# A change to a kernel

A Trainium2 kernel in raw Bass. Each change is traced through the code before it is run; then its result is given, and at the end why.

## The inputs

From the reference program:

~~~python
D_MODEL = 1024
BATCH = 1
SEQ = 1024
DEPTH = 2
DEC_BATCH = 8
DEC_SEQ = 1
PAST_LEN = 4096
PAGE_SIZE = 128
N_AB = (DEPTH + 1) // 2
N_C = DEPTH // 2
SB_HEADS = 8
SB_HEAD_DIM = 64
SB_WIDTH = SB_HEADS * SB_HEAD_DIM
SB_BLOCK = 128
SB_LOGIT_BIAS_INIT = -8.0
GDN_HEADS = 4
GDN_DK = 128
GDN_DV = 128
GDN_WIDTH = GDN_HEADS * GDN_DV
GDN_CONV_DIM = GDN_HEADS * (2 * GDN_DK + GDN_DV)
CONV_W = 4
GDN_CHUNK = 64
AB_SIZES = (SB_WIDTH, SB_WIDTH, SB_WIDTH, SB_WIDTH, GDN_CONV_DIM, GDN_WIDTH, GDN_HEADS, GDN_HEADS)
AB_IN = 4 * SB_WIDTH + GDN_CONV_DIM + GDN_WIDTH + 2 * GDN_HEADS
AB_OUT = SB_WIDTH + GDN_WIDTH
RET_HEADS = 4
RET_DK = D_MODEL // RET_HEADS
RET_DV = 2 * D_MODEL // RET_HEADS
RET_WIDTH = RET_HEADS * RET_DV
RET_CHUNK = 128
ROPE_BASE = 10000.0
C_SIZES = (RET_HEADS * RET_DK, RET_HEADS * RET_DK, RET_WIDTH, RET_WIDTH)
C_IN = 2 * RET_HEADS * RET_DK + 2 * RET_WIDTH
MEM_LEN = 256
XA_HEADS = 4
XA_HEAD_DIM = D_MODEL // XA_HEADS
NORM_EPS = 1e-6
~~~

The reference program's inputs, by name, type and shape:

~~~text
x_prompt: float32 [1, 1024, 1024]
x_sample: float32 [8, 1, 1024]
mem_prompt: float32 [1, 256, 1024]
cache_sb_k: float32 [1, 320, 128, 8, 64]
cache_sb_v: float32 [1, 320, 128, 8, 64]
state_gdn: float32 [1, 8, 4, 128, 128]
state_gdn_conv: float32 [1, 8, 3, 1536]
state_ret: float32 [1, 8, 4, 256, 512]
cache_mem_k: float32 [2, 8, 256, 4, 256]
cache_mem_v: float32 [2, 8, 256, 4, 256]
page_table: int32 [8, 32]
norm_mix_g: float32 [2, 1024]
norm_xa_g: float32 [2, 1024]
w_in_ab: float32 [1, 1024, 4104]
sb_logit_bias: float32 [1, 8]
conv_w_gdn: float32 [1, 4, 1536]
gdn_a_log: float32 [1, 4]
gdn_dt_bias: float32 [1, 4]
gdn_norm_g: float32 [1, 128]
w_out_ab: float32 [1, 1024, 1024]
w_in_c: float32 [1, 1024, 6144]
ret_norm_g: float32 [1, 512]
w_out_c: float32 [1, 2048, 1024]
xa_wq: float32 [2, 1024, 1024]
xa_wk: float32 [2, 1024, 1024]
xa_wv: float32 [2, 1024, 1024]
xa_wo: float32 [2, 1024, 1024]
norm_final_g: float32 [1024]
~~~

## The kernel

This version passes the check below. Parts that the changes do not touch are left out, as marked.

~~~python
import concourse.bass as bass
import numpy as np
from concourse import mybir
from contextlib import ExitStack
D = 1024
T = 1024
S = 8
NT = T + S
MEM = 256
PAST_PAGES = 32
PAGE = 128
N_PHYS = 320
SBH, SBD = 8, 64
GH = 4
XH, XD = 4, 256
RH = 4
KT = D // 128
NCH = 3
CH = NT // NCH
CHUNK = 128
# ... lines 21 to 23 left out
GDN_SCALE = 128 ** -0.5
AB_Q, AB_K, AB_GATES, AB_V, AB_QKV = 0, 4, 8, 9, 13
AB_Z = 25
AB_GZ = 29
AB_TILES = 33
C_Q, C_K, C_V, C_PLAIN, C_Z, C_TILES = 0, 8, 16, 32, 32, 48
# ... lines 30 to 36 stand in the diff
CONST_W = _at
def constants():
    c = np.zeros((128, CONST_W), np.float32)
    p = np.arange(128)[:, None]
    f = np.arange(128)[None, :]
    def put(name, value):
        a, b = CONST[name]
        c[:value.shape[0], a:b] = value
# ... lines 45 to 47 left out
    put("neg_tri", -(p >= f).astype(np.float32))
    put("tri", (p <= f).astype(np.float32))
    put("strict_up", (p < f).astype(np.float32))
    lv = []
    for n in range(7):
        b = 1 << n
        lv.append(((p // (2 * b) == f // (2 * b)) & (p // b % 2 == 1) & (f // b % 2 == 0)).astype(np.float32))
# ... lines 55 to 62 stand in the diff
def rope_tables():
    inv = np.float32(10000.0) ** (-np.arange(128, dtype=np.float32) / np.float32(128))
    pos = np.concatenate([np.arange(T), np.full(S, PAST_PAGES * PAGE)]).astype(np.float32)
    ang = inv.astype(np.float32)[:, None] * pos[None, :]
    return np.stack([np.cos(ang), np.sin(ang)], axis=1).astype(np.float32)
RETC_W = 128 + 128 + 3
def retention_tables():
# ... lines 70 to 72 left out
    scale = np.float32(XD ** -0.5)
# ... lines 74 to 81 left out
class Kit:
    used = ()
    def semaphore(self, name):
        s = self.nc.alloc_semaphore(name)
        self.used = (*self.used, s)
        return s
    def recycle(self, most=100):
# ... lines 89 to 101 left out
def loop(eng, n, body):
    body(0, True)
    if n > 1:
        with eng.Fori(1, n) as i:
            body(i, False)
def dram_tile(ap, t):
    return ap[bass.ds(t, 1)].rearrange("o p n -> (o p) n")
def linear(k, w, w0, n_tiles, hi, lo, tokens, n_chunks, func=None, out=None, out0=0, resid=None):
# ... lines 110 to 112 left out
    with ExitStack() as ctx:
        def sb(name, shape, dt=f32):
            return ctx.enter_context(nc.sbuf_tensor(k.name(name), shape, dt))
        def sem(name):
            return [k.semaphore(k.name(f"{name}{u}")) for u in range(2)]
# ... lines 118 to 121 left out
        loaded, hi_done, lo_done = sem("w_loaded"), sem("w_hi_done"), sem("w_lo_done")
        mm_done, evac_done, stored = sem("mm_done"), sem("evac_done"), sem("stored")
        ps = k.ps
        def acc(u):
            return ps[:, 3 * u:3 * u + n_chunks, 0:ch]
        block = ctx.enter_context(nc.Block())
        @block.sync
        def _(sp):
            def store(i, u):
                sp.wait_ge(evac_done[u], i + 1)
                sp.dma_start(dram_tile(out, out0 + 2 * i + u), stage[:, u, :]).then_inc(stored[u], 16)
# ... lines 133 to 163 left out
                def body(i, first, us):
                    for u in us:
                        hi_of(i, first, (u,))
                        split_lo(dve, i, u, first)
# ... lines 168 to 180 left out
            def _(act):
                seq(act, n_tiles, split_hi(act, act.copy))
            @block.gpsimd
            def _(pool):
                def body(i, first, us):
                    for u in us:
                        split_lo(pool, i, u, first)
                seq(pool, n_tiles, body)
# ... lines 189 to 217 left out
        def sb(name, shape):
            return ctx.enter_context(nc.sbuf_tensor(k.name(name), shape, f32))
        def sem(name):
            return k.semaphore(k.name(name))
# ... lines 222 to 225 left out
        y_done, hi_done, lo_done, stored = sem("y_done"), sem("hi_done"), sem("lo_done"), [sem("st0"), sem("st1")]
        x, ps, ones = k.x, k.ps, k.c("ones")
        block = ctx.enter_context(nc.Block())
# ... lines 229 to 279 left out
def load_split(k, src, src0, hi, lo, tokens):
# ... lines 281 to 283 left out
    with ExitStack() as ctx:
        y = ctx.enter_context(nc.sbuf_tensor(k.name("in_raw"), [128, SLOTS, tokens], f32))
        loaded = [k.semaphore(k.name(f"loaded{u}")) for u in range(SLOTS)]
        hi_done = k.semaphore(k.name("hi_done"))
        lo_done = k.semaphore(k.name("lo_done"))
        block = ctx.enter_context(nc.Block())
        @block.sync
        def _(sp):
            for kt in range(KT):
                if kt >= SLOTS:
                    sp.wait_ge(lo_done, kt - SLOTS + 1)
                sp.dma_start(y[:, kt % SLOTS, :], src[src0 + kt]).then_inc(loaded[kt % SLOTS], 16)
        @block.scalar
        def _(act):
            for kt in range(KT):
                act.wait_ge(loaded[kt % SLOTS], 16 * (kt // SLOTS + 1))
                act.copy(hi[:, kt, :], y[:, kt % SLOTS, :]).then_inc(hi_done, 1)
# ... lines 301 to 309 left out
    nc, ALU, AF, f32, f32r, ps = k.nc, k.ALU, k.AF, k.f32, k.f32r, k.ps
# ... lines 311 to 321 left out
        _, c, i = SB_STEPS[t % NS]
# ... lines 323 to 326 left out
        def sb(name, shape, dt=f32):
            return ctx.enter_context(nc.sbuf_tensor(k.name(name), shape, dt))
        def sem(name):
            return k.semaphore(k.name(name))
# ... lines 331 to 334 left out
        vt, gate, gated = sb("v_t", [128, T]), sb("gate", [128, T]), sb("gated", [128, T])
# ... lines 336 to 346 left out
        bias_in, v_in, gate_in, tables_done, vt_done, vnext_done, vtok_done = (
            sem(x) for x in ("bias_in", "v_in", "gate_in", "tables", "vt_done", "vnext", "vtok_done"))
        z_done, zc_done, e_done, l_done, sp_done, hi_done, lo_done = (
            sem(x) for x in ("z", "zc", "e", "l", "sp", "sp_hi", "sp_lo"))
        acc_done, sum_done, a_done, av_done, og_done, stored, zeroed = (
            sem(x) for x in ("acc", "sum", "a", "av", "og", "stored", "zeroed"))
        block = ctx.enter_context(nc.Block())
# ... lines 354 to 365 left out
            def store(p):
                sp.dma_start(dram_tile(og, p)[:, 0:T], gated[:, :]).then_inc(stored, 16)
# ... lines 368 to 502 left out
            def values(p):
                dve.wait_ge(vnext_done, 2 * p + 2)
                dve.wait_ge(av_done, NS * p)
                dve.tensor_copy(vtok[:, :, :], vnext[:, :, :]).then_inc(vtok_done, 1)
# ... lines 507 to 542 left out
            def values(p, half, bank, dst):
                act.wait_ge(vt_done, 2 * p + half + 1)
                act.copy(dst[:, 4 * half:4 * half + 4].rearrange("p t n -> p (t n)"), ps[:, bank, :]).then_inc(vnext_done, 1)
# ... lines 546 to 619 left out
    nc, ALU, AF, f32, f32r, ps = k.nc, k.ALU, k.AF, k.f32, k.f32r, k.ps
# ... lines 621 to 627 left out
        def sb(name, shape, dt=f32):
            return ctx.enter_context(nc.sbuf_tensor(k.name(name), shape, dt))
        def sem(name):
            return k.semaphore(k.name(name))
# ... lines 632 to 635 left out
        pt = sb("page_table", [1, S * NP], mybir.dt.int32)
        qs, gate = sb("qs", [128, 4, S]), sb("gate", [128, 4, S])
# ... lines 638 to 640 left out
        prod = sb("prod", [128, G * 512])
# ... lines 642 to 644 left out
        om = sb("masked", [128, 512])
        osT, gated = sb("osT", [128, 4, S]), sb("gated", [128, 4, S])
        loaded = [sem(f"w_loaded{n}") for n in range(NPOS)]
        hi_done, lo_done, mm_done, evac_done = sem("w_hi"), sem("w_lo"), sem("mm"), sem("evac")
        stored = [sem(f"w_stored{n}") for n in range(5)]
# ... lines 650 to 653 left out
        k_in, v_in = [sem("k_in0"), sem("k_in1")], [sem("v_in0"), sem("v_in1")]
        block = ctx.enter_context(nc.Block())
# ... lines 656 to 766 left out
                dve.tensor_tensor(om[:, :], ps[:, OB, :], k.c("sb_diag"), ALU.mult).then_inc(om_done, 1)
# ... lines 768 to 911 left out
        def sb(name, shape):
            return ctx.enter_context(nc.sbuf_tensor(k.name(name), shape, f32))
        def sem(name):
            return [k.semaphore(k.name(f"{name}{u}")) for u in range(2)]
# ... lines 916 to 922 left out
        loaded, chain, y_done, act_done, tail_done, stored = (
            sem(n) for n in ("loaded", "chain", "y", "silu", "tail", "stored"))
        zeroed = k.semaphore(k.name("zeroed"))
        block = ctx.enter_context(nc.Block())
# ... lines 927 to 954 left out
        def _(pool):
            pool.memset(x[:, :, 0:3], 0.0).then_inc(zeroed, 1)
# ... lines 957 to 992 left out
    nc, ALU, AF, f32, ps = k.nc, k.ALU, k.AF, k.f32, k.ps
    N = GH
    with ExitStack() as ctx:
        def sb(name, shape):
            return ctx.enter_context(nc.sbuf_tensor(k.name(name), shape, f32))
        def sem(name):
            return [k.semaphore(k.name(f"{name}{u}")) for u in range(2)]
        x, sq, r, y = (sb(n, [128, 2, NT]) for n in ("l2_x", "l2_sq", "l2_r", "l2_y"))
        loaded, sq_done, ss_done, log_done, r_done, y_done, stored = (
            sem(n) for n in ("loaded", "sq", "ss", "log", "r", "y", "stored"))
        block = ctx.enter_context(nc.Block())
# ... lines 1004 to 1058 left out
    nc, ALU, AF, f32, ps = k.nc, k.ALU, k.AF, k.f32, k.ps
# ... lines 1060 to 1062 left out
        def sb(name, shape):
            return ctx.enter_context(nc.sbuf_tensor(k.name(name), shape, f32))
# ... lines 1065 to 1075 left out
    nc, ALU, AF, f32, ps = k.nc, k.ALU, k.AF, k.f32, k.ps
    NG, NTT = NCK * GH, NCK + 1
    with ExitStack() as ctx:
        def sb(name, shape):
            return ctx.enter_context(nc.sbuf_tensor(k.name(name), shape, f32))
        def sem(name):
            return k.semaphore(k.name(name))
# ... lines 1083 to 1092 left out
            sem(n) for n in ("loaded", "zeroed", "transposed", "gt", "x", "clip", "e", "u", "ru", "rest", "rest2",
                             "ln", "log1p", "sp", "al", "g", "sums", "row", "row_copied", "c0", "c1", "c2", "c3",
                             "c1b", "beta", "eg", "sel", "sel_sum", "gs"))
        block = ctx.enter_context(nc.Block())
        rows = lambda v: v[:, None, :].broadcast_to((128, NTT, GH))
        flat = lambda v: v[:, 0:NCK, :].rearrange("p t h -> p (t h)")
        @block.sync
        def _(sp):
            sp.dma_start(raw[:, :], ab[AB_GATES][0:8, :]).then_inc(loaded, 16)
            sp.dma_start(al[:, :], a_log.broadcast_to((128, GH))).then_inc(loaded, 16)
            sp.dma_start(db[:, :], dt_bias.broadcast_to((128, GH))).then_inc(loaded, 16)
        @block.gpsimd
        def _(pool):
            pool.memset(gt[:, NCK, :], 0.0).then_inc(zeroed, 1)
# ... lines 1107 to 1190 left out
    nc, ALU, AF, f32, ps = k.nc, k.ALU, k.AF, k.f32, k.ps
# ... lines 1192 to 1194 left out
        def sb(name, shape):
            return ctx.enter_context(nc.sbuf_tensor(k.name(name), shape, f32))
        def sem(name):
            return k.semaphore(k.name(name))
        q, kk, v = (sb(n, [128, GH, 2 * CHUNK]) for n in ("gq", "gk", "gv"))
        col = sb("gcol", [128, 4, NP])
# ... lines 1201 to 1204 left out
        loaded, col_done, diff_done, clip_done, exp_done, dec_done = (
            sem(n) for n in ("loaded", "col", "diff", "clip", "exp", "dec"))
        kk_done, qk_done, a0_done, attn_done = sem("kk"), sem("qk"), sem("a0d"), sem("attn")
        bm_done, p1_done, m1_done, p2_done, p3_done, t_done, tt_done = (
            sem(n) for n in ("bm", "p1", "m1d", "p2", "p3", "td", "ttd"))
        kt_done, vt_done, kbe_done, kd_done, vb_done, w_done, u_done, wc_done, uc_done, er_done, qe_done = (
            sem(n) for n in ("kt", "vt", "kbed", "kd", "vbd", "w", "u", "wc", "uc", "er", "qe"))
# ... lines 1212 to 1226 left out
        block = ctx.enter_context(nc.Block())
# ... lines 1228 to 1274 left out
                            dve.tensor_tensor(t_[:, :, :], mask(k.c("ident")), m1[:, :, :], ALU.subtract).then_inc(t_done, 1)
# ... lines 1276 to 1281 left out
                        dve.tensor_tensor(tt[:, :, :], mask(k.c("ident")), banks(2), ALU.subtract).then_inc(tt_done, 1)
# ... lines 1283 to 1349 left out
def gdn_states(k, conv, og, gains, ab, cols, gs, state_in, state_p, state_s, w_all, u_all, attn_all, qe_all, kd_all):
    k.recycle()
    nc, ALU, AF, f32, ps = k.nc, k.ALU, k.AF, k.f32, k.ps
    NS = GH * S
    with ExitStack() as outer:
        o_all = outer.enter_context(nc.sbuf_tensor(k.name("gdn_o"), [128, GH, NT], f32))
        with ExitStack() as ctx:
            def sb(name, shape):
                return ctx.enter_context(nc.sbuf_tensor(k.name(name), shape, f32))
            def sem(name):
                return k.semaphore(k.name(name))
# ... lines 1361 to 1415 left out
            def _(sp):
                sp.wait_ge(s_done, NCK + 1)
                sp.dma_start(state_p, s[:, NCK % 2]).then_inc(stored, 16)
                sp.wait_ge(stored, 16)
        with ExitStack() as ctx:
            def sb(name, shape):
                return ctx.enter_context(nc.sbuf_tensor(k.name(name), shape, f32))
            def sem(name):
                return k.semaphore(k.name(name))
# ... lines 1425 to 1428 left out
                sem(n) for n in ("loaded", "ks", "dec", "m", "d", "vn", "rows", "st", "o", "oc", "stored"))
# ... lines 1430 to 1478 left out
            def _(act):
                act.wait_ge(o_done, 1)
                act.copy(o_all[:, :, T:NT], ps[:, 1, 0:NS].rearrange("p (h s) -> p h s", h=GH)).then_inc(oc_done, 1)
        head_norms(k, o_all, GH, 1, gains, G_GDN, ab, AB_GZ, og, GH)
def head_norms(k, o, groups, subs, gains, g_col, gate, gate0, og, og0):
    k.recycle()
    nc, ALU, AF, f32, ps = k.nc, k.ALU, k.AF, k.f32, k.ps
    N = groups * subs
    with ExitStack() as ctx:
        def sb(name, shape):
            return ctx.enter_context(nc.sbuf_tensor(k.name(name), shape, f32))
        def sem(name):
            return k.semaphore(k.name(name))
# ... lines 1492 to 1494 left out
        loaded, stored = [sem("ld0"), sem("ld1")], [sem("st0"), sem("st1")]
        block = ctx.enter_context(nc.Block())
        @block.sync
        def _(sp):
            def store(t):
                sp.wait_ge(y_done, t + 1)
                sp.dma_start(og[og0 + t], y[:, t % 2, :]).then_inc(stored[t % 2], 16)
# ... lines 1502 to 1512 left out
        def _(act):
# ... lines 1514 to 1520 left out
            for g in range(groups):
# ... lines 1522 to 1526 left out
                act.activation(r[:, g % 2, :].rearrange("p (c n) -> p c n", c=NCH), ps[:, 3 * (g % 2):3 * (g % 2) + 3, 0:CH],
                               AF.Ln, bias=k.c("eps"), scale=1.0 / (128 * subs)).then_inc(log_done, 1)
                act.wait_ge(log_done, g + 1)
                act.activation(r[:, g % 2, :], r[:, g % 2, :], AF.Exp, scale=-0.5).then_inc(r_done, 1)
# ... lines 1531 to 1542 left out
        def _(dve):
            for t in range(N):
# ... lines 1545 to 1547 left out
                if t >= 2:
                    dve.wait_ge(stored[t % 2], 16 * (t // 2))
                gc = g_col + j
                dve.scalar_tensor_tensor(y[:, t % 2, :], o[:, t, :], gains[:, gc:gc + 1], r[:, g % 2, :], ALU.mult,
                                         ALU.mult).then_inc(n_done, 1)
# ... lines 1553 to 1803 stand in the diff
        def sb(name, shape):
            return ctx.enter_context(nc.sbuf_tensor(k.name(name), shape, f32))
        cs = sb("rope", [128, 2, NT])
        qk = [(sb("ret_q", [128, 2, NT]), sb("ret_k", [128, 2, NT])) for _ in range(2)]
        x, t = sb("rot_x", [128, 2, 2, NT]), sb("rot_t", [128, 2, NT])
# ... lines 1809 to 1812 left out
def rotate(eng, ALU, cs, x, t, dst, waits, parts, done):
    n = 0
    for j in range(2):
        eng.wait_ge(waits[j], 16)
        for half, (a, b, op) in enumerate(((0, 1, ALU.subtract), (1, 0, ALU.add))):
# ... lines 1818 to 1823 left out
            eng.tensor_tensor(dst[j][:, half, :], t[:, 0], t[:, 1], op).then_inc(done, 1)
def rotary(k, cc, rope, cs, x, t, q, kk):
    k.recycle()
    nc = k.nc
    with ExitStack() as ctx:
        table = k.semaphore(k.name("table"))
        loaded = [k.semaphore(k.name(f"loaded{j}")) for j in range(2)]
        parts, done = k.semaphore(k.name("products")), k.semaphore(k.name("rotated"))
        block = ctx.enter_context(nc.Block())
        @block.sync
        def _(sp):
            sp.dma_start(cs[:, :, :], rope).then_inc(table, 16)
            for j, t0 in enumerate((C_Q, C_K)):
                sp.dma_start(x[:, j], cc[t0:t0 + 2].rearrange("t p n -> p t n")).then_inc(loaded[j], 16)
        @block.vector
        def _(dve):
            dve.wait_ge(table, 16)
            rotate(dve, k.ALU, cs, x, t, (q, kk), loaded, parts, done)
def retention_head(k, cc, h, ret_const, q, kk, og, gains, state_in, state_p, state_s, rotation):
    k.recycle()
    nc, ALU, AF, f32, ps = k.nc, k.ALU, k.AF, k.f32, k.ps
    NSL = 4
    NV = 4
    DV = 4
    assert NCK == S
    with ExitStack() as ctx:
        def sb(name, shape):
            return ctx.enter_context(nc.sbuf_tensor(k.name(name), shape, f32))
        def sem(name):
            return k.semaphore(k.name(name))
        rc = sb("ret_c", [128, RETC_W])
        vt = sb("ret_vt", [128, NV, DV, 128])
# ... lines 1856 to 1867 left out
        v_in = [sem(f"v_in{u}") for u in range(NV)]
        out_stored, new_stored = ([sem(f"{n}{u}") for u in range(2)] for n in ("out_st", "new_st"))
        old_in = [sem(f"old{j}") for j in range(NSL)]
        i_done, in_done, kt_done, kz_done, vt_done, v_done, qx_done, o_done, ds_done, s_done = (
            sem(n) for n in ("i", "inner", "kt", "kz", "vt", "v", "qx", "o", "ds", "s"))
        sq_done, ss_done, log_done, r_done, y_done, out_done = (sem(n) for n in ("sq", "ss", "log", "r", "y", "out"))
        ks_done, rows_done, scaled, new_done, so_done = (sem(n) for n in ("ks", "rows", "scaled", "new", "so"))
# ... lines 1875 to 1882 left out
        block = ctx.enter_context(nc.Block())
        @block.sync
        def _(sp):
            def values(c):
# ... lines 1887 to 2063 left out
        def _(act):
# ... lines 2065 to 2074 left out
            def scale(n):
# ... lines 2076 to 2085 left out
            def inverse_root(c):
# ... lines 2087 to 2090 left out
                act.activation(rr, ps[:, 1, SS:SS + width(c)], AF.Ln, bias=k.c("eps"),
                               scale=1.0 / (128 * DV)).then_inc(log_done, 1)
# ... lines 2093 to 2109 left out
            def _(pool):
                cs, x, t, *qk = rotation
                rotate(pool, ALU, cs, x, t, qk, x_in, parts, rotated)
# ... lines 2113 to 2123 left out
def trunk_program(nc, ins, outs, upto=99):
    k = Kit()
    k.nc, k.ALU, k.AF, k.AX = nc, mybir.AluOpType, mybir.ActivationFunctionType, mybir.AxisListType
# ... lines 2127 to 2129 left out
    def name(x):
        count[0] += 1
        return f"{x}_{count[0]}"
    k.name = name
    with ExitStack() as ctx:
        def scratch(n, shape):
            return nc.dram_tensor(n, shape, f32, kind="Internal").ap()
        ab = scratch("ab", (AB_TILES, 128, NT))
        cc = scratch("cc", (C_TILES, 128, NT))
        og = scratch("og", (16, 128, NT))
        xq = scratch("xq", (KT, 128, NT))
        conv = scratch("conv", (12, 128, NT))
        k.ps = ctx.enter_context(nc.psum_tensor("ps", [128, 8, 512], f32))
# ... lines 2143 to 2147 left out
        def load_residual(x, *more):
            with ExitStack() as stack:
                got = k.semaphore(name("residual_loaded"))
                block = stack.enter_context(nc.Block())
                @block.sync
                def _(sp):
                    for dst, src in ((x[:, :, :], ins["x_t"].rearrange("t p n -> p t n")), *more):
                        sp.dma_start(dst, src).then_inc(got, 16)
                    sp.wait_ge(got, 16 * (1 + len(more)))
# ... lines 2157 to 2162 left out
        with a as hi, b as lo, c as m_hi, d as m_lo:
            with nc.sbuf_tensor("layer0_in", [128, KT, NT], f32) as x:
# ... lines 2165 to 2188 left out
        def project_out(w, w0, tile0):
            a, b = halves(NT)
            with a as hi, b as lo:
                load_split(k, og, tile0, hi, lo, NT)
                linear(k, w, w0, KT, hi, lo, NT, NCH, resid=x)
        def cross_attention(layer):
            a, b = halves(NT)
# ... lines 2196 to 2203 stand in the diff
        if upto < 6:
            return
        a, b = halves(NT)
        with a as hi, b as lo:
            norm(k, gains, G_MIX + KT, hi, lo)
            linear(k, ins["w_c"], 0, C_PLAIN, hi, lo, NT, NCH, func=AF.Copy, out=cc)
# ... lines 2210 to 2217 left out
def copy_out(k, pairs):
    nc = k.nc
    with ExitStack() as ctx:
        done = ctx.enter_context(nc.semaphore(k.name("copied")))
        block = ctx.enter_context(nc.Block())
        @block.sync
        def _(sp):
            for dst, src in pairs:
                sp.dma_start(dst, src).then_inc(done, 16)
            sp.wait_ge(done, 16 * len(pairs))
def weight_tiles(w):
    kk, f = w.shape
# ... lines 2230 to 2239 left out
def kernel(**inputs):
# ... lines 2241 to 2244 left out
    ins = {n: nc.dram_tensor(f"in_{n}", arrays[n].shape, mybir.dt.from_np(arrays[n].dtype), kind="ExternalInput").ap()
           for n in INPUTS}
    outs = {n: nc.dram_tensor(f"out_{n}", shape, mybir.dt.float32, kind="ExternalOutput").ap()
# ... lines 2248 to 2252 left out
def layout(inputs):
# ... lines 2254 to 2256 left out
    q, kk, v, z, qkv, gz, ga, gb = (w[:, cuts[j]:cuts[j + 1]] for j in range(8))
# ... lines 2258 to 2289 left out
def unpack(got):
    y = from_tiles(got["y_t"])
    kv, vv = from_tiles(got["sb_k_t"]), from_tiles(got["sb_v_t"])
    mem = [from_tiles(got["mem_kv_t"][8 * j:8 * j + 8]) for j in range(4)]
# ... lines 2294 to 2303 left out
~~~

## The check

Each version is built for the chip and then run in the instruction-level simulator with its race detector on. The run must end, and the outputs must be finite and agree with the reference within bounds. A version can fail by a data race, a semaphore race, a deadlock, NaN or inf, wrong values, a read of memory that it has not written, or a refusal by the build. The simulator fills memory that was never written with NaN and refuses most reads of bytes that still belong to an earlier tile. The race detector takes semaphore waits and drains, with what follows from them, as order. Queue order serves between TensorE's matmuls and transposes, except in the row-tile case below; on another engine it does not order a compute instruction's write after an earlier compute instruction's read, whatever the distance. It also counts as data races, when nothing orders them, two engines on one PSUM bank and 32-partition quadrant, reads included; two matmuls from different row tiles of one tiling mode into one bank and quadrant; and two Pool instructions in which different Q7 cores both read or both write the same 16 partitions, the cores being counted from each operand's start partition. A wait on an engine's compute instruction covers its earlier compute instructions. Most reads of SBUF or PSUM bytes last written under another tensor's name are refused, padding included.

## Change 1, to the kernel above

~~~diff
--- before.py
+++ after.py
@@ -30,7 +30,7 @@
 CONST = {}
 _at = 0
 for _name, _n in (("ident", 128), ("ones", 128), ("neg_ones", 128), ("neg_tri", 128), ("tri", 128),
-                  ("strict_up", 128), ("levels", 7 * 128), ("sb_diag", 512), ("xa_diag", 1024), ("eps", 1),
+                  ("strict_up", 128), ("levels", 7 * 128), ("sb_diag", 512), ("xs_diag", 512), ("xs_pick", 2 * S), ("eps", 1),
                   ("gq_scale", 2)):
     CONST[_name] = (_at, _at + _n)
     _at += _n
@@ -55,8 +55,9 @@
     put("levels", np.concatenate(lv, axis=1))
     on = (p // 32 == p % 32 // 8) & (np.arange(512)[None, :] // 64 == p % 8)
     put("sb_diag", on.astype(np.float32))
-    h = np.arange(4)[:, None]
-    put("xa_diag", (np.arange(1024)[None, :] // 256 == h).astype(np.float32))
+    put("xs_diag", (p < 64) * (p // 32 * 2 + np.arange(512)[None, :] // 256 == p % 4).astype(np.float32))
+    j = np.arange(2 * S)[None, :]
+    put("xs_pick", ((p // 32 == j // S) & (p % 32 // XH == j % S)).astype(np.float32))
     put("eps", np.full((128, 1), EPS, np.float32))
     put("gq_scale", np.broadcast_to(np.array([128 ** -0.5, 1.0], np.float32), (128, 2)))
     return c
@@ -1553,251 +1554,305 @@
                 dve.wait_ge(n_done, t + 1)
                 dve.wait_ge(loaded[t % 2], 16 * (t // 2 + 1))
                 dve.tensor_tensor(y[:, t % 2, :], y[:, t % 2, :], z[:, t % 2, :], ALU.mult).then_inc(y_done, 1)
-def xa_prompt(k, xq, kv, kv0, og):
+def cross_attend(k, xq, kv, kv0, mem_k, mem_v, s0, og):
     k.recycle()
     nc, ALU, AF, f32, ps = k.nc, k.ALU, k.AF, k.f32, k.ps
-    NB = T // 128
+    NB = 4
+    BT = NB * 128
+    PER = T // BT
+    NBATCH = XH * PER
     MB = MEM // 128
+    NR = S * XH
+    NKV = 4
+    SCALE = XD ** -0.5
+    HALF = D // 2
+    MID = NBATCH // 2
+    PV_SLOTS = [(MID, 2)] + [(n, j) for n in range(MID + 1, NBATCH) for j in range(3)]
+    assert len(PV_SLOTS) > S and 2 * MID == S
     with ExitStack() as ctx:
         def sb(name, shape):
             return ctx.enter_context(nc.sbuf_tensor(k.name(name), shape, f32))
         def sem(name):
             return k.semaphore(k.name(name))
-        q = sb("xa_q", [128, 2, T])
-        kk, vt = sb("xa_k", [128, 2, MEM]), sb("xa_vt", [128, 2, MEM])
+        q = sb("xa_q", [128, 2, 2, T])
+        kk, vt = sb("xa_k", [128, 2, 2, MEM]), sb("xa_vt", [128, 2, 2, MEM])
         v = sb("xa_v", [128, MB, XD])
-        p = sb("xa_p", [128, NB, MEM])
-        pt = sb("xa_pt", [128, MB, T])
-        mx, nmx, sm, rs = (sb(n, [128, NB]) for n in ("xa_mx", "xa_nmx", "xa_sum", "xa_rs"))
-        o = sb("xa_o", [128, 2, T])
-        (loaded, vt_done, v_done, s_done, mx_done, nmx_done, e_done, rs_done, p_done, t_done, pt_done, o_done,
-         oc_done, stored) = (sem(n) for n in ("loaded", "vt", "v", "s", "mx", "nmx", "e", "rs", "p", "t", "pt", "o",
-                                              "oc", "stored"))
+        p = sb("xa_p", [128, 2, NB, MEM])
+        pt = sb("xa_pt", [128, MB, BT])
+        mx, nmx, sm, rs = (sb(n, [128, 2, NB]) for n in ("xa_mx", "xa_nmx", "xa_sum", "xa_rs"))
+        o = sb("xa_o", [128, 2, 2, BT])
+        head_in, stored = ([sem(f"{n}{u}") for u in range(2)] for n in ("head_in", "stored"))
+        (vt_done, v_done, s_done, mx_done, nmx_done, e_done, rs_done, p_done, t_done, pt_done, o_done, oc_done) = (
+            sem(n) for n in ("vt", "v", "s", "mx", "nmx", "e", "rs", "p", "t", "pt", "o", "oc"))
+        qs = sb("xs_q", [128, KT, S])
+        cached = sb("xs_kv", [128, NKV, MB, D])
+        prod = sb("xs_prod", [128, MB, D])
+        z = sb("xs_z", [128, MB, NR])
+        zt = sb("xs_zt", [NR, MEM])
+        smx, snmx, ssm, srs = (sb(n, [NR, 1]) for n in ("xs_mx", "xs_nmx", "xs_sum", "xs_rs"))
+        spt = sb("xs_pt", [128, MB, NR])
+        om = sb("xs_masked", [2 * NR, HALF])
+        so = sb("xs_o", [128, KT, S])
+        cached_in = [sem(f"cached{j}") for j in range(NKV)]
+        (q_in, rows_done, dot_done, zt_done, smx_done, snmx_done, se_done, srs_done, sp_done, st_done, spt_done,
+         pv_done, om_done, col_done, so_done, so_stored) = (
+            sem(n) for n in ("q_in", "rows", "dot", "zt", "smx", "snmx", "se", "srs", "sp", "st", "spt", "pv", "om",
+                             "col", "so", "so_st"))
         block = ctx.enter_context(nc.Block())
         @block.sync
         def _(sp):
-            def body(h, first):
-                if not first:
-                    sp.wait_ge(oc_done, 4 * h)
+            def head(h):
+                u = h % 2
+                if h >= 2:
+                    sp.wait_ge(s_done, PER * (h - 1))
+                    sp.wait_ge(vt_done, h - 1)
+                for dst, src in ((q, xq[2 * h:2 * h + 2, :, 0:T]), (kk, kv[kv0 + 2 * h:kv0 + 2 * h + 2]),
+                                 (vt, kv[kv0 + 8 + 2 * h:kv0 + 8 + 2 * h + 2])):
+                    sp.dma_start(dst[:, u], src.rearrange("t p n -> p t n")).then_inc(head_in[u], 16)
+            def cache(i):
+                if i >= S + NKV:
+                    sp.wait_ge(pv_done, i - S - NKV + 1)
+                elif i >= NKV:
+                    sp.wait_ge(dot_done, i - NKV + 1)
+                src = mem_k[s0 + i] if i < S else mem_v[s0 + i - S]
+                sp.dma_start(cached[:, i % NKV], src.rearrange("(b p) n -> p b n", p=128)).then_inc(cached_in[i % NKV], 16)
+            def store(n):
+                sp.wait_ge(oc_done, n + 1)
+                sp.dma_start(og[2 * (n // PER):2 * (n // PER) + 2, :, BT * (n % PER):BT * (n % PER) + BT]
+                             .rearrange("t p n -> p t n"), o[:, n % 2]).then_inc(stored[n % 2], 16)
+            head(0)
+            sp.dma_start(qs[:, :, :], xq[:, :, T:NT].rearrange("t p n -> p t n")).then_inc(q_in, 16)
+            cache(0)
+            cache(1)
+            head(1)
+            cache(2)
+            cache(3)
+            for n in range(NBATCH):
+                if n >= 1:
+                    store(n - 1)
+                if n % PER == 0 and 2 <= n // PER + 1 < XH:
+                    head(n // PER + 1)
                 for j in range(2):
-                    sp.dma_start(q[:, j, :], dram_tile(xq, 2 * h + j)[:, 0:T]).then_inc(loaded, 16)
-                    sp.dma_start(kk[:, j, :], dram_tile(kv, kv0 + 2 * h + j)).then_inc(loaded, 16)
-                    sp.dma_start(vt[:, j, :], dram_tile(kv, kv0 + 8 + 2 * h + j)).then_inc(loaded, 16)
-                sp.wait_ge(oc_done, 4 * h + 4)
-                for j in range(2):
-                    sp.dma_start(dram_tile(og, 2 * h + j)[:, 0:T], o[:, j, :]).then_inc(stored, 16)
-            loop(sp, XH, body)
-            sp.wait_ge(stored, 32 * XH)
+                    if NKV + 2 * n + j < 2 * S:
+                        cache(NKV + 2 * n + j)
+            store(NBATCH - 1)
+            sp.wait_ge(so_done, S)
+            sp.dma_start(og[0:KT, :, T:NT].rearrange("t p n -> p t n"), so[:, :, :]).then_inc(so_stored, 16)
+            sp.wait_ge(so_stored, 16)
+            for u in range(2):
+                sp.wait_ge(stored[u], 16 * (NBATCH // 2))
         @block.tensor
         def _(pe):
-            def body(h, first):
-                pe.wait_ge(loaded, 96 * (h + 1))
+            def scores(n):
+                h = n // PER
+                if n % PER == 0:
+                    pe.wait_ge(head_in[h % 2], 48 * (h // 2 + 1))
+                if n >= 1:
+                    pe.wait_ge(e_done, NB * n)
+                for b in range(NB):
+                    a = BT * (n % PER) + 128 * b
+                    for j in range(2):
+                        last = pe.matmul(ps[:, b // 2, MEM * (b % 2):MEM * (b % 2) + MEM], q[:, h % 2, j, a:a + 128],
+                                         kk[:, h % 2, j, :], start=(j == 0), stop=(j == 1))
+                last.then_inc(s_done, 1)
+            def values(h):
+                if h >= 1:
+                    pe.wait_ge(oc_done, PER * h)
                 for m in range(MB):
                     for j in range(2):
                         last = pe.transpose(ps[:, 4, (2 * m + j) * 128:(2 * m + j) * 128 + 128],
-                                            vt[:, j, 128 * m:128 * m + 128], k.c("ident"))
+                                            vt[:, h % 2, j, 128 * m:128 * m + 128], k.c("ident"))
                 last.then_inc(vt_done, 1)
-                def scores(b):
-                    if b >= 2:
-                        pe.wait_ge(e_done, NB * h + b - 1)
-                    for j in range(2):
-                        last = pe.matmul(ps[:, b % 2, 0:MEM], q[:, j, 128 * b:128 * b + 128], kk[:, j, :],
-                                         start=(j == 0), stop=(j == 1))
-                    last.then_inc(s_done, 1)
-                def transposes(b):
-                    pe.wait_ge(p_done, NB * h + b + 1)
-                    if b >= 2:
-                        pe.wait_ge(pt_done, NB * h + b - 1)
+            def transposes(n):
+                pe.wait_ge(p_done, n + 1)
+                if n >= 1:
+                    pe.wait_ge(pt_done, n)
+                for m in range(MB):
+                    for b in range(NB):
+                        last = pe.transpose(ps[:, 2 + m, 128 * b:128 * b + 128], p[:, n % 2, b, 128 * m:128 * m + 128],
+                                            k.c("ident"))
+                last.then_inc(t_done, 1)
+            def outputs(n):
+                pe.wait_ge(pt_done, n + 1)
+                if n % PER == 0:
+                    pe.wait_ge(v_done, n // PER + 1)
+                if n >= 1:
+                    pe.wait_ge(oc_done, n)
+                for j in range(2):
                     for m in range(MB):
-                        last = pe.transpose(ps[:, 2 + b % 2, 128 * m:128 * m + 128], p[:, b, 128 * m:128 * m + 128],
-                                            k.c("ident"))
-                    last.then_inc(t_done, 1)
-                def outputs(c):
-                    pe.wait_ge(pt_done, NB * h + 4 * c + 4)
-                    for j in range(2):
-                        for m in range(MB):
-                            last = pe.matmul(ps[:, 4 + 2 * c + j, :], v[:, m, 128 * j:128 * j + 128],
-                                             pt[:, m, 512 * c:512 * c + 512], start=(m == 0), stop=(m == MB - 1))
-                        last.then_inc(o_done, 1)
-                scores(0)
-                scores(1)
-                pe.wait_ge(v_done, h + 1)
-                for b in range(NB):
-                    transposes(b)
-                    if b + 2 < NB:
-                        scores(b + 2)
-                    if b == 5:
-                        outputs(0)
-                outputs(1)
-            loop(pe, XH, body)
+                        last = pe.matmul(ps[:, 4 + j, :], v[:, m, 128 * j:128 * j + 128], pt[:, m, :], start=(m == 0),
+                                         stop=(m == MB - 1))
+                last.then_inc(o_done, 1)
+            def rows(s):
+                if s == 0:
+                    pe.wait_ge(q_in, 16)
+                else:
+                    pe.wait_ge(dot_done, s)
+                for f in range(KT):
+                    last = pe.matmul(ps[:, 6 + f // 4, f % 4 * 128:f % 4 * 128 + 128],
+                                     qs[:, f, s:s + 1].broadcast_to((128, 128)), k.c("ident"), start=True, stop=True)
+                last.then_inc(rows_done, 1)
+            def sample_weights_in():
+                pe.wait_ge(dot_done, S)
+                for m in range(MB):
+                    last = pe.transpose(ps[0:NR, 6, 128 * m:128 * m + 128], z[:, m, :], k.c("ident"))
+                last.then_inc(zt_done, 1)
+            def sample_weights_out():
+                pe.wait_ge(sp_done, 1)
+                for m in range(MB):
+                    last = pe.transpose(ps[:, 7, NR * m:NR * m + NR], zt[:, 128 * m:128 * m + 128],
+                                        k.c("ident")[0:NR, 0:NR])
+                last.then_inc(st_done, 1)
+            def weighted(s):
+                pe.wait_ge(cached_in[(S + s) % NKV], 16 * ((S + s) // NKV + 1))
+                if s == 0:
+                    pe.wait_ge(spt_done, 1)
+                else:
+                    pe.wait_ge(om_done, s)
+                for m in range(MB):
+                    for c in range(2):
+                        last = pe.matmul(ps[NR * c:NR * c + NR, 6, :], spt[:, m, :],
+                                         cached[:, s % NKV, m, HALF * c:HALF * c + HALF], start=(m == 0),
+                                         stop=(m == MB - 1), skip_group_check=True)
+                last.then_inc(pv_done, 1)
+            def columns(s):
+                pe.wait_ge(om_done, s + 1)
+                if s == 0:
+                    pe.wait_ge(spt_done, 1)
+                else:
+                    pe.wait_ge(so_done, s)
+                for f in range(KT):
+                    c = f // 4
+                    last = pe.matmul(ps[:, 7, f:f + 1], om[:, f % 4 * 128:f % 4 * 128 + 128],
+                                     k.c("xs_pick")[0:2 * NR, S * c + s:S * c + s + 1], start=True, stop=True)
+                last.then_inc(col_done, 1)
+            def beside(n, j):
+                if n < MID and j != 1:
+                    rows(2 * n + j // 2)
+                if n == MID and j == 0:
+                    sample_weights_in()
+                if n == MID and j == 1:
+                    sample_weights_out()
+                if (n, j) in PV_SLOTS:
+                    i = PV_SLOTS.index((n, j))
+                    if i < S:
+                        weighted(i)
+                    if 1 <= i <= S:
+                        columns(i - 1)
+            scores(0)
+            for n in range(NBATCH):
+                if n % PER == 0:
+                    values(n // PER)
+                if n + 1 < NBATCH:
+                    scores(n + 1)
+                beside(n, 0)
+                transposes(n)
+                beside(n, 1)
+                outputs(n)
+                beside(n, 2)
         @block.vector
         def _(dve):
-            def body(h, first):
-                if not first:
-                    dve.wait_ge(pt_done, NB * h)
-                def maximum(b):
-                    dve.wait_ge(s_done, NB * h + b + 1)
-                    dve.tensor_reduce(mx[:, b:b + 1], ps[:, b % 2, 0:MEM], k.AX.X, ALU.max).then_inc(mx_done, 1)
-                    dve.wait_ge(mx_done, NB * h + b + 1)
-                    dve.tensor_scalar(nmx[:, b:b + 1], mx[:, b:b + 1], -XD ** -0.5, None, ALU.mult).then_inc(nmx_done, 1)
-                maximum(0)
-                maximum(1)
-                for b in range(NB):
-                    dve.wait_ge(e_done, NB * h + b + 1)
-                    dve.reciprocal(rs[:, b:b + 1], sm[:, b:b + 1]).then_inc(rs_done, 1)
-                    dve.wait_ge(rs_done, NB * h + b + 1)
-                    dve.tensor_scalar(p[:, b, :], p[:, b, :], rs[:, b:b + 1], None, ALU.mult).then_inc(p_done, 1)
-                    if b + 2 < NB:
-                        maximum(b + 2)
-                    if b >= 1:
-                        copy_pt(h, b - 1)
-                copy_pt(h, NB - 1)
-            def copy_pt(h, b):
-                dve.wait_ge(t_done, NB * h + b + 1)
-                dve.tensor_copy(pt[:, :, 128 * b:128 * b + 128],
-                                ps[:, 2 + b % 2, 0:MEM].rearrange("p (m n) -> p m n", m=MB)).then_inc(pt_done, 1)
-            loop(dve, XH, body)
-        @block.scalar
-        def _(act):
-            def body(h, first):
-                act.wait_ge(vt_done, h + 1)
-                act.copy(v[:, :, :].rearrange("p m d -> p (m d)"), ps[:, 4, :]).then_inc(v_done, 1)
-                for b in range(NB):
-                    act.wait_ge(nmx_done, NB * h + b + 1)
-                    act.activation(p[:, b, :], ps[:, b % 2, 0:MEM], AF.Exp, bias=nmx[:, b:b + 1], scale=XD ** -0.5,
-                                   accum_out=sm[:, b:b + 1]).then_inc(e_done, 1)
-                    if b == 7:
-                        outputs(h, 0, first)
-                outputs(h, 1, first)
-            def outputs(h, c, first):
-                if c == 0 and not first:
-                    act.wait_ge(stored, 32 * h)
-                for j in range(2):
-                    act.wait_ge(o_done, 4 * h + 2 * c + j + 1)
-                    act.copy(o[:, j, 512 * c:512 * c + 512], ps[:, 4 + 2 * c + j, :]).then_inc(oc_done, 1)
-            loop(act, XH, body)
-def xa_sample(k, xq, mem_k, mem_v, s0, og):
-    k.recycle()
-    nc, ALU, AF, f32, ps = k.nc, k.ALU, k.AF, k.f32, k.ps
-    MB = MEM // 128
-    NR = S * XH
-    with ExitStack() as ctx:
-        def sb(name, shape):
-            return ctx.enter_context(nc.sbuf_tensor(k.name(name), shape, f32))
-        def sem(name):
-            return k.semaphore(k.name(name))
-        qs = sb("xs_q", [128, KT, S])
-        qr = sb("xs_q_rows", [128, 2, D])
-        kc, vc = sb("xs_k", [128, 2, MB, D]), sb("xs_v", [128, 2, MB, D])
-        prod = sb("xs_prod", [128, MB, D])
-        z = sb("xs_z", [128, MB, NR])
-        zt = sb("xs_zt", [NR, MEM])
-        mx, nmx, sm, rs = (sb(n, [NR, 1]) for n in ("xs_mx", "xs_nmx", "xs_sum", "xs_rs"))
-        pt = sb("xs_pt", [128, MB, NR])
-        om = sb("xs_masked", [XH, D])
-        o = sb("xs_o", [128, KT, S])
-        (q_in, qb_done, qr_done, prod_done, z_done, zt_done, mx_done, nmx_done, e_done, rs_done, p_done, t_done,
-         pt_done, pv_done, om_done, col_done, o_done, stored) = (
-            sem(n) for n in ("q_in", "qb", "qr", "prod", "z", "ztd", "mx", "nmx", "e", "rs", "p", "t", "ptd", "pv",
-                             "om", "col", "o", "stored"))
-        k_in, v_in = [sem("k0"), sem("k1")], [sem("v0"), sem("v1")]
-        block = ctx.enter_context(nc.Block())
-        @block.sync
-        def _(sp):
-            sp.dma_start(qs[:, :, :], xq[:, :, T:NT].rearrange("t p n -> p t n")).then_inc(q_in, 16)
-            for s in range(S):
-                if s >= 2:
-                    sp.wait_ge(prod_done, s - 1)
-                sp.dma_start(kc[:, s % 2], mem_k[s0 + s].rearrange("(b p) n -> p b n", p=128)).then_inc(k_in[s % 2], 16)
-            for s in range(S):
-                if s >= 2:
-                    sp.wait_ge(pv_done, s - 1)
-                sp.dma_start(vc[:, s % 2], mem_v[s0 + s].rearrange("(b p) n -> p b n", p=128)).then_inc(v_in[s % 2], 16)
-            sp.wait_ge(o_done, S)
-            sp.dma_start(og[0:KT, :, T:NT].rearrange("t p n -> p t n"), o[:, :, :]).then_inc(stored, 16)
-            sp.wait_ge(stored, 16)
-        @block.tensor
-        def _(pe):
-            pe.wait_ge(q_in, 16)
-            for s in range(S):
-                if s >= 2:
-                    pe.wait_ge(qr_done, s - 1)
-                for f in range(KT):
-                    last = pe.matmul(ps[:, 2 * (s % 2) + f // 4, f % 4 * 128:f % 4 * 128 + 128],
-                                     qs[:, f, s:s + 1].broadcast_to((128, 128)), k.c("ident"), start=True, stop=True)
-                last.then_inc(qb_done, 1)
-            pe.wait_ge(z_done, S)
-            for m in range(MB):
-                last = pe.transpose(ps[0:NR, 4, 128 * m:128 * m + 128], z[:, m, :], k.c("ident"))
-            last.then_inc(zt_done, 1)
-            pe.wait_ge(p_done, 1)
-            for m in range(MB):
-                last = pe.transpose(ps[:, 5, NR * m:NR * m + NR], zt[:, 128 * m:128 * m + 128],
-                                    k.c("ident")[0:NR, 0:NR])
-            last.then_inc(t_done, 1)
-            pe.wait_ge(pt_done, 1)
-            def columns(s):
-                pe.wait_ge(om_done, s + 1)
+            def maxima(n):
+                dve.wait_ge(s_done, n + 1)
+                if n >= 2:
+                    dve.wait_ge(e_done, NB * (n - 1))
+                dve.tensor_reduce(mx[:, n % 2, :], ps[:, 0:2, :].rearrange("p b (c m) -> p (b c) m", c=2), k.AX.X,
+                                  ALU.max).then_inc(mx_done, 1)
+                dve.wait_ge(mx_done, n + 1)
+                dve.tensor_scalar(nmx[:, n % 2, :], mx[:, n % 2, :], -SCALE, None, ALU.mult).then_inc(nmx_done, 1)
+            def weights(n):
+                dve.wait_ge(e_done, NB * (n + 1))
+                dve.reciprocal(rs[:, n % 2, :], sm[:, n % 2, :]).then_inc(rs_done, 1)
+                dve.wait_ge(rs_done, n + 1)
+                dve.tensor_tensor(p[:, n % 2], p[:, n % 2], rs[:, n % 2, :, None].broadcast_to((128, NB, MEM)),
+                                  ALU.mult).then_inc(p_done, 1)
+            def dots(s):
+                dve.wait_ge(cached_in[s % NKV], 16 * (s // NKV + 1))
+                dve.wait_ge(rows_done, s + 1)
                 if s >= 1:
-                    pe.wait_ge(o_done, s)
-                for f in range(KT):
-                    last = pe.matmul(ps[:, 6, f:f + 1], om[:, f * 128:f * 128 + 128], k.c("ones")[0:XH, 0:1],
-                                     start=True, stop=True)
-                last.then_inc(col_done, 1)
-            for s in range(S):
-                pe.wait_ge(v_in[s % 2], 16 * (s // 2 + 1))
-                if s >= 2:
-                    pe.wait_ge(om_done, s - 1)
-                for c in range(2):
-                    for m in range(MB):
-                        last = pe.matmul(ps[0:XH, 2 * (s % 2) + c, :], pt[:, m, XH * s:XH * s + XH],
-                                         vc[:, s % 2, m, 512 * c:512 * c + 512], start=(m == 0), stop=(m == MB - 1))
-                last.then_inc(pv_done, 1)
-                if s >= 1:
-                    columns(s - 1)
-            columns(S - 1)
-        @block.scalar
-        def _(act):
-            for s in range(S):
-                act.wait_ge(qb_done, s + 1)
-                if s >= 2:
-                    act.wait_ge(prod_done, s - 1)
-                act.copy(qr[:, s % 2, :].rearrange("p (b n) -> p b n", b=2),
-                         ps[:, 2 * (s % 2):2 * (s % 2) + 2, :]).then_inc(qr_done, 1)
-            act.wait_ge(nmx_done, 1)
-            act.activation(zt[:, :], ps[0:NR, 4, 0:MEM], AF.Exp, bias=nmx[:, :], scale=XD ** -0.5,
-                           accum_out=sm[:, :]).then_inc(e_done, 1)
-            act.wait_ge(t_done, 1)
-            act.copy(pt[:, :, :].rearrange("p m n -> p (m n)"), ps[:, 5, 0:MB * NR]).then_inc(pt_done, 1)
-            for s in range(S):
-                act.wait_ge(col_done, s + 1)
-                act.copy(o[:, :, s], ps[:, 6, 0:KT]).then_inc(o_done, 1)
-        @block.vector
-        def _(dve):
-            for s in range(S):
-                dve.wait_ge(k_in[s % 2], 16 * (s // 2 + 1))
-                dve.wait_ge(qr_done, s + 1)
-                if s >= 1:
-                    dve.wait_ge(z_done, s)
-                dve.tensor_tensor(prod[:, :, :], kc[:, s % 2], qr[:, s % 2, None, :].broadcast_to((128, MB, D)),
-                                  ALU.mult).then_inc(prod_done, 1)
-                dve.wait_ge(prod_done, s + 1)
-                dve.tensor_reduce(z[:, :, XH * s:XH * s + XH], prod[:, :, :].rearrange("p m (h d) -> p m h d", h=XH),
-                                  k.AX.X, ALU.add).then_inc(z_done, 1)
-            dve.wait_ge(zt_done, 1)
-            dve.tensor_reduce(mx[:, :], ps[0:NR, 4, 0:MEM], k.AX.X, ALU.max).then_inc(mx_done, 1)
-            dve.wait_ge(mx_done, 1)
-            dve.tensor_scalar(nmx[:, :], mx[:, :], -XD ** -0.5, None, ALU.mult).then_inc(nmx_done, 1)
-            dve.wait_ge(e_done, 1)
-            dve.reciprocal(rs[:, :], sm[:, :]).then_inc(rs_done, 1)
-            dve.wait_ge(rs_done, 1)
-            dve.tensor_scalar(zt[:, :], zt[:, :], rs[:, :], None, ALU.mult).then_inc(p_done, 1)
-            for s in range(S):
+                    dve.wait_ge(dot_done, s)
+                for m in range(MB):
+                    for h in range(XH):
+                        f = slice(XD * h, XD * h + XD)
+                        last = dve.scalar_tensor_tensor(prod[:, m, f], cached[:, s % NKV, m, f], 1.0,
+                                                        ps[:, 6 + h // 2, XD * (h % 2):XD * (h % 2) + XD], ALU.mult,
+                                                        ALU.mult, accum_out=z[:, m, XH * s + h:XH * s + h + 1])
+                last.then_inc(dot_done, 1)
+            def sample_max():
+                dve.wait_ge(zt_done, 1)
+                dve.tensor_reduce(smx[:, :], ps[0:NR, 6, 0:MEM], k.AX.X, ALU.max).then_inc(smx_done, 1)
+                dve.wait_ge(smx_done, 1)
+                dve.tensor_scalar(snmx[:, :], smx[:, :], -SCALE, None, ALU.mult).then_inc(snmx_done, 1)
+            def sample_weights():
+                dve.wait_ge(se_done, 1)
+                dve.reciprocal(srs[:, :], ssm[:, :]).then_inc(srs_done, 1)
+                dve.wait_ge(srs_done, 1)
+                dve.tensor_scalar(zt[:, :], zt[:, :], srs[:, :], None, ALU.mult).then_inc(sp_done, 1)
+            def masked(s):
                 dve.wait_ge(pv_done, s + 1)
                 if s >= 1:
                     dve.wait_ge(col_done, s)
-                dve.tensor_tensor(om[:, :].rearrange("h (c n) -> h c n", c=2), ps[0:XH, 2 * (s % 2):2 * (s % 2) + 2, :],
-                                  k.c("xa_diag")[0:XH, :].rearrange("h (c n) -> h c n", c=2), ALU.mult).then_inc(om_done, 1)
+                dve.tensor_tensor(om[:, :], ps[0:2 * NR, 6, :], k.c("xs_diag")[0:2 * NR, :], ALU.mult).then_inc(om_done, 1)
+            def beside(n, j):
+                if n < MID and j != 1:
+                    dots(2 * n + j // 2)
+                if n == MID and j == 0:
+                    sample_max()
+                    sample_weights()
+                if (n, j) in PV_SLOTS and PV_SLOTS.index((n, j)) < S:
+                    masked(PV_SLOTS.index((n, j)))
+            maxima(0)
+            weights(0)
+            for n in range(NBATCH):
+                if n + 1 < NBATCH:
+                    maxima(n + 1)
+                beside(n, 0)
+                if n + 1 < NBATCH:
+                    weights(n + 1)
+                beside(n, 1)
+                beside(n, 2)
+        @block.scalar
+        def _(act):
+            def exponentials(n):
+                act.wait_ge(nmx_done, n + 1)
+                if n >= 2:
+                    act.wait_ge(t_done, n - 1)
+                for b in range(NB):
+                    act.activation(p[:, n % 2, b, :], ps[:, b // 2, MEM * (b % 2):MEM * (b % 2) + MEM], AF.Exp,
+                                   bias=nmx[:, n % 2, b:b + 1], scale=SCALE,
+                                   accum_out=sm[:, n % 2, b:b + 1]).then_inc(e_done, 1)
+            def copy_out(n):
+                act.wait_ge(o_done, n + 1)
+                if n >= 2:
+                    act.wait_ge(stored[n % 2], 16 * (n // 2))
+                act.copy(o[:, n % 2], ps[:, 4:6, :]).then_inc(oc_done, 1)
+            def beside(n, j):
+                if n == MID and j == 0:
+                    act.wait_ge(snmx_done, 1)
+                    act.activation(zt[:, :], ps[0:NR, 6, 0:MEM], AF.Exp, bias=snmx[:, :], scale=SCALE,
+                                   accum_out=ssm[:, :]).then_inc(se_done, 1)
+                if n == MID and j == 1:
+                    act.wait_ge(st_done, 1)
+                    act.copy(spt[:, :, :].rearrange("p m n -> p (m n)"), ps[:, 7, 0:MB * NR]).then_inc(spt_done, 1)
+                if (n, j) in PV_SLOTS and 1 <= PV_SLOTS.index((n, j)) <= S:
+                    s = PV_SLOTS.index((n, j)) - 1
+                    act.wait_ge(col_done, s + 1)
+                    act.copy(so[:, :, s], ps[:, 7, 0:KT]).then_inc(so_done, 1)
+            exponentials(0)
+            for n in range(NBATCH):
+                if n >= 1:
+                    copy_out(n - 1)
+                if n % PER == 0:
+                    act.wait_ge(vt_done, n // PER + 1)
+                    act.copy(v[:, :, :].rearrange("p m d -> p (m d)"), ps[:, 4, :]).then_inc(v_done, 1)
+                if n + 1 < NBATCH:
+                    exponentials(n + 1)
+                beside(n, 0)
+                act.wait_ge(t_done, n + 1)
+                act.copy(pt[:, :, :], ps[:, 2:4, :]).then_inc(pt_done, 1)
+                beside(n, 1)
+                beside(n, 2)
+            copy_out(NBATCH - 1)
 def retention(k, cc, og, gains, rope, ret_const, state_in, state_p, state_s):
     nc, f32 = k.nc, k.f32
     with ExitStack() as ctx:
@@ -2196,8 +2251,7 @@
             with a as hi, b as lo:
                 norm(k, gains, G_XA + KT * layer, hi, lo)
                 linear(k, ins["w_xq"], KT * layer, KT, hi, lo, NT, NCH, func=AF.Copy, out=xq)
-            xa_prompt(k, xq, outs["mem_kv_t"], 16 * layer, og)
-            xa_sample(k, xq, ins["mem_k"], ins["mem_v"], S * layer, og)
+            cross_attend(k, xq, outs["mem_kv_t"], 16 * layer, ins["mem_k"], ins["mem_v"], S * layer, og)
             project_out(ins["w_xo"], KT * layer, 0)
         project_out(ins["w_oab"], 0, 0)
         cross_attention(0)
~~~

### Trace

1. The diff in order.
 - `CONST`: `xa_diag` (1024) leaves; `xs_diag` (512) and `xs_pick` (2·S = 16) come in.
 - `constants()`: the two new tables are filled.
 - `xa_prompt` and `xa_sample` become one block, `cross_attend`. PSUM banks are 0-1 scores, 2-3 transposed weights, 4-5 values/outputs, 6-7 the sample path. SBUF gains two head slots, a four-slot cache `cached` for K then V, and two-slot `p`, `o`, `mx`, `nmx`, `sm`, `rs`. The semaphores are new.
 - The call site makes one call instead of two.

2. Constants. `xs_diag` row p < 64 keeps column n where `p//32*2 + n//256 == p%4`. Row 32c + 4s' + h has p%4 = h, and half c column n belongs to head 2c + n//256, so the mask is right. `xs_pick` column S·c + s selects rows 32c + 4s .. +3. The shapes are [128,512] and [128,16], matching their widths. No printed line outside the removed block names `xa_diag`.

3. Geometry. BT = 512, PER = 2, NBATCH = 8, MID = 4. `PV_SLOTS` is (4,2), (5,0) .. (7,2): ten entries, above S = 8. Index 8 is (7,1), where `columns(7)` runs. `2 * MID == S` holds, so `dots` 0..7 sit at n = 0..3, j = 0 and 2.

4. Is a head slot overwritten early? `head(2)` waits `s_done` 2 and `vt_done` 1: scores(0), scores(1) and values(0), the readers of slot 0. `head(3)` waits 4 and 2. PE waits `48 * (h // 2 + 1)`, three DMAs each, and head(2) increments only after PE passed 48. Both the data and the semaphore are ordered.

5. Cache slots. K s uses slot s%4; V s has i = 8+s, the same residue. cache(4) waits `dot_done` 1; cache(11) waits 8; cache(12) waits `pv_done` 1; cache(15) waits 4. Each is the previous tenant's last reader. DVE waits 16 or 32, PE waits 48 or 64 at `(S + s) // NKV + 1`. The third DMA on a semaphore follows a `dot_done` that implies the second landed, so no count can be filled by a mixture.

6. Scores, banks 0-1. scores(n) waits `e_done` 4n, so exponentials(n-1) have read, after `nmx_done` and thus after the maximum. The j = 0 start clears bits only after the neighbouring group in the bank is complete, so its data stays.

7. Do two-slot statistics race on DVE, where queue order does not order a write after a read? maxima(2) waits `e_done` 4: exponentials(0) followed `nmx_done` 1, so `mx[:,0]` and `nmx[:,0]` are free. For `rs`, weights(2) waits `e_done` 12; exponentials(2) waited `t_done` 1, transposes(0) waited `p_done` 1, which is the reader of `rs[:,0]`. The same chain frees `p` and `sm`. At n = 7 the numbers are `e_done` 24, `t_done` 6, `p_done` 6. Closed.

8. Banks 2-5. transposes(n) waits `pt_done` n. ACT overwrites `pt` after `t_done` n+1, which covers outputs(n-1), earlier on PE. values(h) waits `oc_done` 2h; outputs(2h) waits `v_done` h+1 and `oc_done` 2h. `v` is rewritten after `vt_done` h+1, later on PE than outputs(2h-1). `o` at n = 2 waits `stored[0]` 16, at n = 7 `stored[1]` 48. Bank 4 columns (2m+j)·128 match `v[:, m, 128*j]`. Copies of `ps[:, 2:4, :]` and `ps[:, 4:6, :]` are [128,2,512] on both sides.

9. Sample scores. The broadcast q column against `ident` gives q on every partition, f in bank 6+f//4; head h is bank 6+h//2, offset 256(h%2). `scalar_tensor_tensor` takes one SBUF and one PSUM tensor, legal by the PSUM page of the Trainium skill, which allows one PSUM tensor input. `accum_out` must sum the products into z column 4s+h. The Trainium skill does not say which reduction this form applies; a sum is the natural one. rows(s) waits `dot_done` s, and dots(s) waits it too before rewriting `prod`.

10. Sample softmax at n = 4. The z transposes enter bank 6 after `dot_done` 8. DVE reads, then ACT reads after `snmx_done`, so the two never share the bank. `zt` is scaled after `se_done`; PE writes bank 7 after `sp_done`; ACT copies after `st_done`. weighted(0) waits `spt_done`, which follows all of these.

11. PV. Outputs are `ps[0:32, 6]` and `ps[32:64, 6]` with K = 128. With m outer and c inner, two groups are open in one bank. Does the second start destroy the first? By the PSUM page of the Trainium skill, clearing is per bank and quadrant, and these are quadrants 0 and 1, so each m = 1 product accumulates. The start partition selects the column tile, and both matmuls use all rows, so no row-tile clash arises. Later, weighted(s) waits `om_done` s, masked(s) waits `pv_done` s+1 and `col_done` s, columns(s) waits `om_done` s+1 and `so_done` s. Other samples' rows in the PV product are finite and zeroed by mask or pick. Operands `om` [64,128] and `xs_pick` [64,1] agree, and output f uses half f//4.

12. Deadlock, first trips. scores(0), maxima(0), exponentials(0), weights(0); PE gives values(0) and scores(1) after `e_done` 4; ACT copies `v`, DVE runs maxima(1), ACT exponentials(1). dots(0) needs rows(0), which follows scores(1). Nothing waits backwards.
 At n = 4: scores(5), maxima(5) and exponentials(5) precede the sample softmax on their queues; transposes(4) needs `p_done` 5 from n = 3. At (5,0): weighted(1) and columns(0) need `om_done` 1 from (4,2); masked(1) needs both; ACT copies `so` column 0. At (5,1), columns(1) needs `so_done` 1, already on its way.

13. SP progress. n = 4 issues head(3) before cache(12) and cache(13), whose `pv_done` 1 and 2 come at (4,2) and (5,0). scores(6) at n = 5 therefore has its head. n = 5 needs `pv_done` 4 from (5,2); weighted(4) at (6,0) then has cache(12). store(5), at SP n = 6, feeds copy_out(7). The last trip is `so_done` 8 and `stored` 64 twice; both are reached.

14. Space and first writes. The new block is about 92 KiB per partition beside `x` of 33,024 bytes and about 11 KB of constants, far below 208 KiB. It takes 36 semaphores; the `recycle` body is left out. Every tensor is filled by DMA or an engine before its first read: `z` by all 64 accumulations, `om` whole, `ps[0:64, 6]` by both column tiles.

15. Forecast. No ordering gap, cycle or index error was found. The riskiest access is the bank 6 reuse across rows, softmax and the two-quadrant PV, closed by `pe.wait_ge(spt_done, 1)` and `pe.wait_ge(om_done, s)`. The remaining doubts are `accum_out` on DVE and builder acceptance of the column-tiled pair. A pass is expected.

Verdict before the run: it passes the check (chance of passing: 87 in 100).

### Result

The version passed the check.

## Why change 1 passed

A near version failed with a data race:

~~~text
PsumBankConflict: PSUM bank conflict (core 0): PE WRITE(ps) and the earlier PE WRITE(ps) both use PSUM bank 7, partitions 0-31, and nothing orders them: the earlier instruction is PE instruction #6648 and engine PE is only synchronized with PE instructions through #6632. PSUM collision: two Tensor Engine matmuls from different row tiles (stationary operands at SBUF partitions 0 and 32, tiling mode 32x128) write the same PSUM bank quadrant (partitions 0-127 and 0-127) without ordering. The PE array runs different row tiles of one tiling mode concurrently; on trn2 this is NRT error 1004 (PSUM_COLLISION) at 4 or more fp32 columns per matmul and silently wrong sums at 1-2 columns.
[cut]
~~~

From that version to this one:

~~~diff
--- before.py
+++ after.py
@@ -31,5 +31,5 @@
 _at = 0
 for _name, _n in (("ident", 128), ("ones", 128), ("neg_ones", 128), ("neg_tri", 128), ("tri", 128),
-                  ("strict_up", 128), ("levels", 7 * 128), ("sb_diag", 512), ("xs_diag", 512), ("xs_pick", S), ("eps", 1),
+                  ("strict_up", 128), ("levels", 7 * 128), ("sb_diag", 512), ("xs_diag", 512), ("xs_pick", 2 * S), ("eps", 1),
                   ("gq_scale", 2)):
     CONST[_name] = (_at, _at + _n)
@@ -57,5 +57,6 @@
     put("sb_diag", on.astype(np.float32))
     put("xs_diag", (p < 64) * (p // 32 * 2 + np.arange(512)[None, :] // 256 == p % 4).astype(np.float32))
-    put("xs_pick", ((p < 64) & (p % 32 // XH == np.arange(S)[None, :])).astype(np.float32))
+    j = np.arange(2 * S)[None, :]
+    put("xs_pick", ((p // 32 == j // S) & (p % 32 // XH == j % S)).astype(np.float32))
     put("eps", np.full((128, 1), EPS, np.float32))
     put("gq_scale", np.broadcast_to(np.array([128 ** -0.5, 1.0], np.float32), (128, 2)))
@@ -1722,7 +1723,7 @@
                     pe.wait_ge(so_done, s)
                 for f in range(KT):
-                    r0 = NR * (f // 4)
-                    last = pe.matmul(ps[:, 7, f:f + 1], om[r0:r0 + NR, f % 4 * 128:f % 4 * 128 + 128],
-                                     k.c("xs_pick")[r0:r0 + NR, s:s + 1], start=True, stop=True)
+                    c = f // 4
+                    last = pe.matmul(ps[:, 7, f:f + 1], om[:, f % 4 * 128:f % 4 * 128 + 128],
+                                     k.c("xs_pick")[0:2 * NR, S * c + s:S * c + s + 1], start=True, stop=True)
                 last.then_inc(col_done, 1)
             def beside(n, j):
~~~

The easiest place to break is `columns(s)`: eight one-column matmuls into bank 7, with no wait between them, that must take head halves from different rows of `om`. Outputs with `f // 4 == 0` need rows 0-31, those with 1 need rows 32-63.

The near version sliced the operands to those rows, `om[r0:r0 + NR, ...]` with `r0 = NR * (f // 4)`. The stationary operands then started at partitions 0 and 32, two row tiles of mode 32x128 writing the same quadrants of bank 7. Its message names exactly those partitions, that mode and that bank. The pair is likely an f below 4 and an f of 4 or more in `columns`.

This version feeds all 64 rows for every f, so every stationary operand starts at partition 0. The selection moves into the data: `S * c + s` picks a column of `xs_pick` that `(p // 32 == j // S)` makes zero in the other half. The masked rows there are finite, so they add zero and the sum is unchanged.

The deciding rule is in the message and the PSUM page: different row tiles of one tiling mode may not write one bank and quadrant unordered, and queue order does not help. At one column the message predicts silently wrong sums on trn2. The PV pair in bank 6 takes all 128 rows in both matmuls, and its outputs lie in different column tiles and quadrants.

The trace in hindsight. The forecast was right. One figure is off: step 14 gives the new block about 92 KiB per partition, but the printed shapes sum to 92,304 bytes, about 90 KiB, which leaves its conclusion on space unchanged. Step 11 comes nearest to the deciding place: it clears the PV pair of a row-tile clash and of a lost accumulation, correctly. For `columns` it records that "`om` [64,128] and `xs_pick` [64,1] agree", without asking where the stationary operands start, and step 15 puts the greatest risk in bank 6 while the near version fell in bank 7. So the closest risk was left unargued. The result settles both doubts of step 15 for this check: the sum from `accum_out` on DVE, and builder acceptance of the two column tiles in bank 6. Step 9 had rested the first on a natural reading. Step 14 separately left the semaphore count resting on the omitted `recycle` body.

To carry over. When matmuls that share a PSUM bank take different row ranges of an operand, list the start partition and row count of each stationary operand. Slices at 0 and 32 in one tiling mode are separate row tiles, whose writes to one bank and quadrant queue order does not order, while one full-height operand with zeros in the moving side stays in one.
